# A change to a kernel

A Trainium2 kernel in raw Bass. Each change is traced through the code before it is run; then its result is given, and at the end why.

## The inputs

From the reference program:

~~~python
D_MODEL = 1024
BATCH = 1
SEQ = 256
DEPTH = 2
CHUNK = 64
N_A_LAYERS = DEPTH // 2
N_B_LAYERS = DEPTH - N_A_LAYERS
GMLP_BLOCK = 128
GMLP_WIDTH = D_MODEL
GMLP_GROUPS = 8
GMLP_GROUP_DIM = GMLP_WIDTH // GMLP_GROUPS
N_HEADS = 16
HEAD_DIM = D_MODEL // N_HEADS
LEFT_CHUNKS = 8
BAND = (LEFT_CHUNKS + 1) * CHUNK
PAD = LEFT_CHUNKS * CHUNK
REL_CLIP = 128
REL_SIZE = 2 * REL_CLIP + 1
D_FF = ((8 * D_MODEL // 3 + 127) // 128) * 128
CONV_WIDTH = 3
EPS = 1e-6
NEG_INF = -1e30
PLE_DIM = 256
SB_HEADS = 8
SB_HEAD_DIM = 64
SB_WIDTH = SB_HEADS * SB_HEAD_DIM
RW_HEADS = 8
RW_HEAD_DIM = 64
RW_WIDTH = RW_HEADS * RW_HEAD_DIM
RW_DECAY_LORA = 64
RW_AAA_LORA = 64
RW_GATE_LORA = 160
RW_GN_EPS = 64e-5
RW_IN = 3 * RW_WIDTH + RW_DECAY_LORA + RW_AAA_LORA + RW_GATE_LORA
HYB_IN = 3 * SB_WIDTH + RW_IN
HYB_OUT = SB_WIDTH + RW_WIDTH
MLA_HEADS = 16
MLA_NOPE = 64
MLA_ROPE = 32
MLA_V = 64
MLA_Q_RANK = 384
MLA_KV_RANK = 256
MLA_DOWN = MLA_Q_RANK + MLA_KV_RANK + MLA_ROPE
def setup_inputs(seed=0):
    out = dict(first_inputs(seed))
    for name, value in second_inputs(seed + 1).items():
        if name != "x":
            out[name + "_2"] = value
    return out
def setup_inputs(seed=0):
    import zlib
    import numpy as np
    out = dict(_drawn_inputs(seed))
    spreads = {}
    factors = {'a_v_norm_g': 5.007,
     'a_b_s': 7.592,
     'kv_norm_g': 8.0,
     'b_norm_g': 8.0,
     'f_conv_b': 5.26,
     'ffn_conv_b_2': 8.0,
     'ple_gate_norm_2': 5.866,
     'rw_a0_2': 4.227,
     'rw_k_k_2': 2.999,
     'rw_ln_w_2': 3.168,
     'rw_ln_b_2': 8.0,
     'mla_q_norm_2': 8.0,
     'mla_kv_norm_2': 5.198}
    for name, (base, spread) in spreads.items():
        noise = np.random.default_rng([zlib.crc32(name.encode()), seed]).standard_normal(out[name].shape)
        drawn = base * np.exp(spread * noise) if base else spread * noise
        out[name] = __import__('jax').numpy.asarray(drawn.astype(out[name].dtype))
    for name, factor in factors.items():
        out[name] = (out[name] * factor).astype(out[name].dtype)
    return out
~~~

## The kernel

This version passes the check below. Parts that the changes do not touch are left out, as marked.

~~~python
from contextlib import ExitStack
import numpy as np
import concourse.bass as bass
from concourse import mybir
F32 = mybir.dt.float32
F32R = mybir.dt.float32r
I32 = mybir.dt.int32
ALU = mybir.AluOpType
ACT = mybir.ActivationFunctionType
AX_X = mybir.AxisListType.X
P = 128
T = 256
D = 1024
KD = D // P
FF = 2816
KF = FF // P
PAIRS = KF // 2
# ... lines 18 to 55 left out
EARLY_AT = {n: i for i, n in enumerate(EARLY)}
# ... lines 57 to 60 left out
FOLD_AT = {n: i for i, n in enumerate(FOLDED)}
# ... lines 62 to 91 left out
def build(nc, stream, x_t, vecs, wst, bsp, rel, hyc, w0, lora, mlc, pos, p_t, out):
    with ExitStack() as ctx:
        def sem(name):
            return ctx.enter_context(nc.semaphore(name))
        def sb(name, shape, dt=F32, where=ctx):
            return where.enter_context(nc.sbuf_tensor(name, shape, dt))
# ... lines 98 to 110 left out
        with ExitStack() as ph:
            xt = sb("xt", [P, KD, T], where=ph)
            xA = sb("xA", [P, KD, 2, T], F32R, ph)
            with ExitStack() as f:
                hid = sb("hid", [P, KF, 2, T], F32R, f)
                up_acc = [sb(f"up_acc{i}", [P, 2, T], where=f) for i in range(2)]
# ... lines 117 to 180 left out
        ps = ctx.enter_context(nc.psum_tensor("ps", [P, 8, 512], F32))
        eye, ones = eye_ones[:, 0:P], eye_ones[:, P:2 * P]
        def half(bank, h):
            return ps[:, bank, T * h:T * h + T]
# ... lines 185 to 200 left out
        lo_made = sem("lo_made")
        chunk_used = sem("chunk_used")
# ... lines 203 to 210 left out
        rs_made = sem("rs_made")
        gate_half, tail_sq = sem("gate_half"), sem("tail_sq")
        fin_sq, fin_folded, fin_made, fin_mean, fin_scaled = [
            sem(n) for n in ("fin_sq", "fin_folded", "fin_made", "fin_mean", "fin_scaled")]
        xt_made = sem("xt_made")
        x_hi_made = sem("x_hi_made")
        x_lo_made = sem("x_lo_made")
        raw_hi = sem("raw_hi")
        raw_lo = sem("raw_lo")
        raw_scaled = sem("raw_scaled")
        dve_own = sem("dve_own")
        act_own = sem("act_own")
        up_lin, gate_lin = sem("up_lin"), sem("gate_lin")
        tap_done = sem("tap_done")
        up_conv, gate_conv = sem("up_conv"), sem("gate_conv")
        gate_on = sem("gate_on")
        prod_made = sem("prod_made")
        hid_hi, hid_lo = sem("hid_hi"), sem("hid_lo")
        down_bank = sem("down_bank")
        gm_evac, gm_sums, gm_std, gm_scaled, gm_mixed, gm_masked = [
            sem(n) for n in ("gm_evac", "gm_sums", "gm_std", "gm_scaled", "gm_mixed", "gm_masked")]
        qkv_evac, bias_ready = sem("qkv_evac"), sem("bias_ready")
        bias_landed = sem("bias_landed")
        scored, max_made, exp_made, prob_made, prob_turned, turned_copied, mixed = [
            sem(n) for n in ("scored", "max_made", "exp_made", "prob_made", "prob_turned", "turned_copied", "mixed")]
        o_hi, o_lo = sem("o_hi"), sem("o_lo")
        hy_landed, lora_landed = sem("hy_landed"), sem("lora_landed")
        hy_evac, hy_lin, hy_mixed = sem("hy_evac"), sem("hy_lin"), sem("hy_mixed")
        z_made, log_made, stick_made, after_made, arg_made, w_made, w_masked, sb_mixed, sb_hi, sb_lo = [
            sem(n) for n in ("z_made", "log_made", "stick_made", "after_made", "arg_made", "w_made", "w_masked",
                             "sb_mixed", "sb_hi", "sb_lo")]
# ... lines 242 to 263 left out
        def wait_mat(eng, i, n, but=None):
# ... lines 265 to 289 left out
        class Chunk:
            def __init__(self, first, it=None):
                self.first, self.it, self.slot = first, it, first % RING
            def count(self, more):
                return self.first + more if self.it is None else self.it * RING + (self.first + more)
            def landed(self):
                n = 16 * (self.first // RING + 1)
                return n if self.it is None else self.it * 16 + n
            def ahead(self):
                if self.it is None and self.first + AHEAD >= NCH:
                    return None
                return Chunk(self.first + AHEAD, self.it)
# ... lines 302 to 306 left out
        def wait_up(eng, g):
            if g in ends_chunk:
                eng.wait_ge(chunk_used, ends_chunk[g] + 1)
# ... lines 310 to 312 left out
        def _(sp):
# ... lines 314 to 328 left out
            def load(c):
                sp.wait_ge(lo_made, c + 1 - RING)
# ... lines 331 to 333 left out
            for (first, last), (then, _) in zip(LOOPED, LOOPED[1:]):
                with sp.Fori(first, last) as it:
                    for s in range(RING):
                        sp.wait_ge(lo_made, it * RING + (s + 1 - RING))
                        src = stream[bass.ds(it * RING + s, 1)].rearrange("a p n -> p (a n)")
# ... lines 339 to 346 left out
        def _(pool):
            def add_squares(n):
                pool.wait_ge(sq_made, 4 * n + 2)
                nc.gpsimd.tensor_tensor(xt[:, 0:2, :], xt[:, 0:2, :], xt[:, 2:4, :], ALU.add).then_inc(sq_added, 1)
                if n in FOLDED:
                    pool.wait_ge(sq_made, 4 * n + 3)
                    pool.wait_ge(sq_added, ADDED_BY[n] + 1)
                    nc.gpsimd.tensor_tensor(xt[:, 0:2, :], xt[:, 0:2, :], xt[:, 4:6, :], ALU.add).then_inc(sq_added, 1)
# ... lines 355 to 375 left out
            pool.wait_ge(hid_lo, 3 * PAIRS)
# ... lines 377 to 386 left out
        def _(act):
            own = Own(act, act_own)
            def split_hi(c):
# ... lines 390 to 392 left out
                at_least(act, chunk_used, c.count(1 - RING))
# ... lines 394 to 415 left out
            def root_norm(n):
                act.wait_ge(ss_summed, n + 1)
                inverse_root(rs[:], half(4, 0), D, rs_made)
# ... lines 419 to 433 left out
            def ffn(f, n):
                c0, base, both = C0[f"up{f}"], PAIRS * f, f < 2
                goff = KF if both else 0
                def linear(acc, bank, q, off):
                    for b in range(2):
                        j = 2 * q + b if isinstance(q, int) else q * 2 + b
                        last = nc.scalar.activation(acc[:, b, :], half(bank, b), ACT.Identity,
# ... lines 441 to 443 left out
                def gate(q, par):
                    act.wait_ge(gate_conv, q + (base + 1))
                    nc.scalar.activation(gate_acc[par][:], gate_acc[par][:],
                                         ACT.Silu if both else ACT.Gelu).then_inc(gate_on, 1)
                def round_hid(q, par):
                    act.wait_ge(prod_made, q + (base + 1))
                    nc.scalar.activation(rows(hid, q * 2, 2, 0), up_acc[par][:], ACT.Copy).then_inc(hid_hi, 1)
                def pair(q, par, cu, cg, first=False, second=False):
                    if second and f == 2:
                        gate(q - 1, 1 - par)
                        split_hi(cu.ahead())
                    elif not first:
                        split_hi(cu.ahead())
                        gate(q - 1, 1 - par)
                    if both:
                        act.wait_ge(chunk_used, cu.count(1))
                        if first:
                            act.wait_ge(raw_scaled, SCALED_AT[n] + 1)
                        if not (first or second):
                            act.wait_ge(hid_lo, q + (base - 1))
                        linear(up_acc[par], 2 * par, q, 0).then_inc(up_lin, 1)
                    gate_first = first and f == 2
                    if not gate_first:
                        split_hi(cg.ahead())
                    if not first:
                        round_hid(q - 1, 1 - par)
                    act.wait_ge(chunk_used, cg.count(1))
                    if first:
                        act.wait_ge(raw_scaled, SCALED_AT[n] + 2)
                    if not (first or second):
                        act.wait_ge(prod_made, q + (base - 1))
                    linear(gate_acc[par], 2 * par + 1, q, goff).then_inc(gate_lin, 1)
                    if gate_first:
                        split_hi(cg.ahead())
                nc.scalar.preload_act_table_set("silu_and_others" if both else "gelu_and_others")
                pair(0, 0, Chunk(c0), Chunk(c0 + 1), first=True)
                pair(1, 1, Chunk(c0 + 2), Chunk(c0 + 3), second=True)
                pair(2, 0, Chunk(c0 + 4), Chunk(c0 + 5))
                with act.Fori(0, (PAIRS - 3) // 2) as it:
                    for j in range(2):
                        pair(it * 2 + (3 + j), (3 + j) % 2, Chunk(c0 + 6 + 2 * j, it), Chunk(c0 + 7 + 2 * j, it))
                gate(PAIRS - 1, (PAIRS - 1) % 2)
                round_hid(PAIRS - 1, (PAIRS - 1) % 2)
                d0 = C0[f"dn{f}"]
                with act.Fori(0, 2) as it:
# ... lines 489 to 548 left out
            def gelu(g):
                act.wait_ge(chunk_used, g + 1)
# ... lines 551 to 587 left out
            def qkv_copy(g):
                act.wait_ge(chunk_used, C0["at_k"] + g + 1)
# ... lines 590 to 680 left out
            def hy_copy(g):
                act.wait_ge(chunk_used, c0 + g + 1)
# ... lines 683 to 812 left out
            def ple(i):
# ... lines 814 to 817 left out
                for b in range(4):
                    if b < 3:
                        act.wait_ge(e_done, 3 * i + b + 1)
                    else:
                        act.wait_ge(chunk_used, c0 + 1)
# ... lines 823 to 827 left out
                for g in range(4):
# ... lines 829 to 831 left out
                    elif i:
# ... lines 833 to 835 left out
                        act.wait_ge(chunk_used, c.count(1))
# ... lines 837 to 839 left out
                    act.wait_ge(chunk_used, c.count(1))
# ... lines 841 to 852 left out
            def split_nope_hi(c):
                act.wait_ge(raw_landed[c.slot], c.landed())
                act.wait_ge(chunk_used, c.count(1 - RING))
# ... lines 856 to 941 left out
        def _(dve):
            own = Own(dve, dve_own)
            def link(ins):
                own.mark(ins)
                own.wait()
            def split_lo(c):
                if c is None:
                    return
                dve.wait_ge(hi_made, c.count(1))
                nc.vector.tensor_tensor(w_lo[c.slot][:], raw[c.slot][:], w_hi[c.slot][:].bitcast(F32),
                                        ALU.subtract).then_inc(lo_made, 1)
            def root(n):
                dve.wait_ge(rs_made, n + 1)
            def fold_squares(n):
                dve.wait_ge(sq_made, 4 * n + 4)
                dve.wait_ge(sq_added, ADDED_BY[n] + 2)
                nc.vector.tensor_tensor(xt[:, 6:8, :], xt[:, 6:8, :], xt[:, 0:2, :], ALU.add).then_inc(sq_folded, 1)
            def refine(y, sums, width, tmp):
                link(nc.vector.tensor_tensor(tmp, y, y, ALU.mult))
                link(nc.vector.scalar_tensor_tensor(out=tmp, in0=sums, scalar=EPS * width, in1=tmp, op0=ALU.add, op1=ALU.mult))
                link(nc.vector.tensor_scalar(tmp, tmp, -0.5 / width, 1.5, ALU.mult, ALU.add))
                link(nc.vector.tensor_tensor(y, y, tmp, ALU.mult))
# ... lines 964 to 968 left out
            def rope_angles():
# ... lines 970 to 975 left out
                link(nc.vector.tensor_copy(ml_ang, ml_pos[:]))
                link(nc.vector.tensor_scalar(ml_ang, ml_ang, col("freq"), None, ALU.mult))
                link(nc.vector.tensor_scalar(ml_n, ml_ang, 1.0 / two_pi, col("turn"), ALU.mult, ALU.add))
                link(nc.vector.tensor_scalar(ml_n, ml_n, magic, None, ALU.add))
                link(nc.vector.tensor_scalar(ml_n, ml_n, magic, None, ALU.subtract))
                for c in (c1, c2, c3):
                    link(nc.vector.scalar_tensor_tensor(out=ml_ang, in0=ml_n, scalar=-c, in1=ml_ang, op0=ALU.mult, op1=ALU.add))
                link(nc.vector.tensor_scalar(ml_ang, ml_ang, col("phase"), None, ALU.add))
# ... lines 984 to 1002 left out
            def scale_early(n, i, c, bank):
                dve.wait_ge(chunk_used, c + 1)
                two = ps[:, bank, :].rearrange("p (b t) -> p b t", b=2)
                nc.vector.tensor_tensor(two, two, rs[:].unsqueeze(1).broadcast_to([P, 2, T]),
                                        ALU.mult).then_inc(raw_scaled, 1)
            def add_quarter(b, bank):
                nc.vector.tensor_tensor(hT[:, 2 * b:2 * b + 2, :], hT[:, 2 * b:2 * b + 2, :],
                                        ps[:, bank, :].rearrange("p (b t) -> p b t", b=2),
                                        ALU.add).then_inc(h_updated, 1)
            def add_projection(name, n, banks=(4, 5, 6, 7)):
                for g in range(4):
                    split_lo(Chunk(C0[name] + g).ahead())
                    dve.wait_ge(chunk_used, C0[name] + g + 1)
                    add_quarter(g, banks[g])
# ... lines 1017 to 1021 left out
            def ffn(f, n):
                c0, base, both = C0[f"up{f}"], PAIRS * f, f < 2
                goff = KF if both else 0
                nblk = 2 * KF if both else KF
                taps = 4 if both else 2
                tap0 = 4 * PAIRS * min(f, 2) + 2 * PAIRS * max(f - 2, 0)
                def convolve(acc, bank, q, off, nth):
                    for b in range(2):
                        j = q * 2 + b
                        nc.vector.scalar_tensor_tensor(out=acc[:, b, 2:T], in0=half(bank, b)[:, 0:T - 2],
                                                       scalar=dcol(f"cw{f}", j, off), in1=acc[:, b, 2:T],
                                                       op0=ALU.mult, op1=ALU.add).then_inc(tap_done, 1)
                    for b in range(2):
                        j = q * 2 + b
                        dve.wait_ge(tap_done, q * taps + (tap0 + nth + b + 1))
                        last = nc.vector.scalar_tensor_tensor(out=acc[:, b, 1:T], in0=half(bank, b)[:, 0:T - 1],
# ... lines 1038 to 1044 stand in the diff
                        up = up_acc[par][:]
                    else:
                        up = ps[:, 2 * par, :].rearrange("p (b t) -> p b t", b=2)
                        if isinstance(q, int) and q == 0:
# ... lines 1049 to 1060 stand in the diff
                            scale_early(n, i, c0 + i, i)
                    elif product_first:
                        product(q - 1, 1 - par)
                        split_lo(Chunk(c0 + 1).ahead())
                        split_lo(cu.ahead())
                    else:
                        split_lo(cu.ahead())
                    if both:
# ... lines 1069 to 1075 stand in the diff
                    convolve(gate_acc[par], 2 * par + 1, q, goff, taps - 2).then_inc(gate_conv, 1)
                    if not first:
                        rest_hid(q - 1, 1 - par)
# ... lines 1079 to 1087 stand in the diff
                with dve.Fori(0, 2) as it:
                    for s in range(RING):
                        split_lo(Chunk(d0 + s, it).ahead())
                if f == 2:
                    rope_angles()
                if f >= 2:
                    dve.wait_ge(p_hi, f - 1)
                    nc.vector.tensor_tensor(pl_x[:, :, 1, :], pl_in[:], pl_x[:, :, 0, :].bitcast(F32),
                                            ALU.subtract).then_inc(p_lo, 1)
                for s in range(8, PAIRS - 1):
                    split_lo(Chunk(d0 + s).ahead())
                for b in range(4):
                    if b < 3:
                        dve.wait_ge(down_bank, 3 * f + b + 1)
                    else:
                        dve.wait_ge(chunk_used, d0 + PAIRS)
# ... lines 1104 to 1110 left out
                if n + 1 == N_HY:
                    for b in (0, 4):
                        dve.wait_ge(sq_made, 4 * N_HY + b // 2 + 2)
                        own.mark(nc.vector.tensor_tensor(xt[:, b + 2:b + 4, :], xt[:, b + 2:b + 4, :], xt[:, b:b + 2, :],
                                                         ALU.add))
                    own.wait()
                    nc.vector.tensor_tensor(xt[:, 6:8, :], xt[:, 6:8, :], xt[:, 2:4, :], ALU.add).then_inc(sq_folded, 1)
                    dve.wait_ge(fin_sq, 4)
                    for i in (2, 3):
                        own.mark(nc.vector.tensor_tensor(slot[i][:, 0:2, :], slot[i][:, 0:2, :], slot[i][:, 2:4, :], ALU.add))
                    own.wait()
                    nc.vector.tensor_tensor(slot[2][:, 0:2, :], slot[2][:, 0:2, :], slot[3][:, 0:2, :],
                                            ALU.add).then_inc(fin_folded, 1)
                split_lo(Chunk(d0 + PAIRS - 1).ahead())
                if n + 1 == N_AT:
                    split_lo(Chunk(C0["at_k"]).ahead())
            def biased_max(a, m, bias, sign, by=None):
# ... lines 1128 to 1131 left out
                for i in range(2):
                    for t, (lo, hi) in enumerate(((0, P), (P, 384))):
                        n = 4 * m + 2 * i + t
                        last = nc.vector.tensor_tensor_reduce(pr[:, i, lo:hi], ps[:, 4 + i, lo:hi], bias(i, t), sign, 3e38,
                                                              ALU.add, ALU.min, st[:, 0, n:n + 1])
                if by is not None:
                    link(last)
# ... lines 1139 to 1143 left out
            def normalise(a, m):
                dve.wait_ge(exp_made, KD * a + m + 1)
                pr, st = probs[a][m % 3], stats[a]
                link(nc.vector.reciprocal(st[:, 2, 4 * m:4 * m + 4], st[:, 1, 4 * m:4 * m + 4]))
                for i in range(2):
                    for t, (lo, hi) in enumerate(((0, P), (P, 384))):
# ... lines 1150 to 1164 left out
            nc.vector.tensor_tensor(w_lo[0][:, KD * P:CHUNK], raw[0][:, KD * P:CHUNK], w_hi[0][:, KD * P:CHUNK].bitcast(F32),
                                    ALU.subtract).then_inc(lo_made, 1)
# ... lines 1167 to 1172 left out
            nc.vector.tensor_tensor(w_lo[1][:, KD * P:CHUNK], raw[1][:, KD * P:CHUNK], w_hi[1][:, KD * P:CHUNK].bitcast(F32),
                                    ALU.subtract).then_inc(lo_made, 1)
# ... lines 1175 to 1183 left out
            def v_sums(g):
                dve.wait_ge(gm_evac, g + 3)
                for t in range(2):
                    own.mark(nc.vector.tensor_tensor_reduce(
                        gm_junk[:], vnat[:, t, T * g:T * g + T], vnat[:, t, T * g:T * g + T], 1.0, 0.0, ALU.mult,
                        ALU.add, gm_sum[:, 4 * t + g:4 * t + g + 1]))
# ... lines 1190 to 1194 left out
            nc.vector.tensor_reduce(gm_rs[:, 2:4], gm_sum[:].rearrange("p (t g) -> p t g", t=2), AX_X,
                                    ALU.add).then_inc(gm_sums, 1)
# ... lines 1197 to 1199 left out
            for k in range(KD):
# ... lines 1201 to 1209 left out
                link(nc.vector.scalar_tensor_tensor(
                    out=xk, in0=half(4 + k // 2, k % 2).rearrange("p (n i) -> p n i", n=2), scalar=col("a_vnorm", k),
                    in1=bsb[:, k:k + 1, :].broadcast_to([P, 2, P]), op0=ALU.mult, op1=ALU.add))
# ... lines 1213 to 1273 left out
            link(nc.vector.tensor_tensor(col("at_norm0", 0, KD), col("fin1", 0, KD), col("at_norm0", 0, KD), ALU.mult))
# ... lines 1275 to 1277 left out
            link(nc.vector.scalar_tensor_tensor(out=rs[:], in0=half(4, 1), scalar=1.0 / D, in1=fin_rs[:], op0=ALU.mult,
# ... lines 1279 to 1281 left out
            nc.vector.tensor_scalar(om_mu[:], col("rw_mu", 0, 15), -1.0, 1.0, ALU.mult, ALU.add).then_inc(mu_ready, 1)
            root(N_HY)
            link(nc.vector.tensor_tensor(rs[:], rs[:], fin_rs[:], ALU.mult))
# ... lines 1285 to 1289 left out
            def logs(u):
# ... lines 1291 to 1294 left out
                link(nc.vector.scalar_tensor_tensor(out=sb_ls[u % 2][:], in0=z, scalar=0.0, in1=sb_l[u % 2][:],
                                                    op0=ALU.min, op1=ALU.subtract))
                link(nc.vector.tensor_tensor(sb_l[u % 2][:], sb_ls[u % 2][:], z, ALU.subtract))
                nc.vector.tensor_tensor(diagonal(sb_l[u % 2]), diagonal(sb_l[u % 2]), tri, ALU.mult).then_inc(log_made, 1)
            def add_after(u):
                dve.wait_ge(after_made, u + 1)
                nc.vector.tensor_tensor(sb_ls[u % 2][:], sb_ls[u % 2][:],
                                        ps[:, 4 + 2 * (u % 2):6 + 2 * (u % 2), 0:384], ALU.add).then_inc(arg_made, 1)
# ... lines 1303 to 1309 left out
            def shift(g):
                dve.wait_ge(hy_lin, g + 1)
                for b in range(2 if g < 7 else 1):
                    dst = mixed_block(2 * g + b)
                    last = nc.vector.scalar_tensor_tensor(out=dst[:, 1:T], in0=half(hy_bank(g), b)[:, 0:T - 1],
                                                          scalar=col("rw_mu", 2 * g + b), in1=dst[:, 1:T],
                                                          op0=ALU.mult, op1=ALU.add)
# ... lines 1317 to 1332 left out
            for t in range(2):
                dve.wait_ge(w_proj, t + 1)
                nc.vector.tensor_tensor(flat(3)[:, 512 * t:512 * t + 512], ps[:, 2 + t, :], w0b, ALU.add).then_inc(w_arg, 1)
# ... lines 1336 to 1344 left out
            link(nc.vector.tensor_tensor(slot[8][:], slot[8][:], slot[9][:], ALU.mult))
# ... lines 1346 to 1401 left out
            def with_eye(i, dst, factor):
                for b in range(2):
                    dve.wait_ge(mat_done, 2 * MADE_AT.get(i, i) + b + 1)
                    nc.vector.scalar_tensor_tensor(out=part(dst, b), in0=halves(i, b), scalar=float(factor),
                                                   in1=wide(eye64), op0=ALU.mult, op1=ALU.add).then_inc(mat_dve, 1)
# ... lines 1407 to 1418 left out
            for b in range(2):
                nc.vector.scalar_tensor_tensor(out=part(11, b), in0=part(10, b), scalar=-1.0, in1=wide(eye64),
                                               op0=ALU.mult, op1=ALU.add).then_inc(imdt_made, 1)
# ... lines 1422 to 1435 left out
            for c in range(NRCH):
# ... lines 1437 to 1442 left out
                if 1 <= c < 3:
                    dve.wait_ge(g_out, c)
                    for k in (2 * c - 2, 2 * c - 1):
                        nc.vector.scalar_tensor_tensor(out=slot[9][:, k, :], in0=slot[9][:, k, :], scalar=col("rw_lnb", k),
                                                       in1=slot[4][:, k, :], op0=ALU.add, op1=ALU.mult).then_inc(bonus_made, 1)
# ... lines 1448 to 1453 left out
                else:
                    link(nc.vector.tensor_tensor(states[c % 2], states[(c - 1) % 2], small(2), ALU.add))
# ... lines 1456 to 1466 left out
            for b in range(2):
# ... lines 1468 to 1470 left out
                link(nc.vector.tensor_tensor(y, y, slot[14][:, 2 * b:2 * b + 2, :], ALU.mult))
                nc.vector.tensor_tensor(y, y, slot[9][:, 2 * b:2 * b + 2, :], ALU.add).then_inc(ro_made, 1)
# ... lines 1473 to 1477 left out
            for g in range(4):
                if g == 1 or g == 2:
                    split_lo(Chunk(co + g).ahead())
                dve.wait_ge(chunk_used, co + g + 1)
# ... lines 1482 to 1495 left out
            def gate_tail(n):
                for b in range(2):
                    dve.wait_ge(g_on, 8 + b)
                    link(nc.vector.tensor_tensor(pl_sg[1][:, b, :], pl_sg[1][:, b, :], pl_e[:, 6 + b, :], ALU.mult))
                    link(nc.vector.tensor_tensor(hT[:, 6 + b, :], hT[:, 6 + b, :], pl_sg[1][:, b, :], ALU.add))
                    nc.vector.tensor_tensor(xt[:, 6 + b, :], hT[:, 6 + b, :], hT[:, 6 + b, :], ALU.mult).then_inc(tail_sq, 1)
                    gained(6 + b)
            def ple(i):
# ... lines 1504 to 1507 left out
                for evacs, to, by in ((2, 0, 2), (4, 4, 6), (4, 4, 0)):
# ... lines 1509 to 1511 left out
                    added = nc.vector.tensor_tensor(pl_sq[:, to:to + 2, :], pl_sq[:, to:to + 2, :],
                                                    pl_sq[:, by:by + 2, :], ALU.add)
# ... lines 1514 to 1523 left out
                for g in range(4):
# ... lines 1525 to 1531 left out
                    link(nc.vector.tensor_tensor(pl_sg[g % 2][:], pl_sg[g % 2][:], pl_e[:, 2 * g:2 * g + 2, :], ALU.mult))
                    nc.vector.tensor_tensor(hT[:, 2 * g:2 * g + 2, :], hT[:, 2 * g:2 * g + 2, :], pl_sg[g % 2][:],
                                            ALU.add).then_inc(h_updated, 1)
# ... lines 1535 to 1549 left out
            def split_nope_lo(c):
                dve.wait_ge(hi_made, c.count(1))
                nc.vector.tensor_tensor(packed(w_lo[c.slot]), nope(raw[c.slot]), packed(w_hi[c.slot]).bitcast(F32),
                                        ALU.subtract).then_inc(lo_made, 1)
# ... lines 1554 to 1558 left out
            def query_root():
                dve.wait_ge(c_rs, 2)
                y, tmp = ml_tok[:, 0:2], ml_tok[:, 4:6]
                link(nc.vector.tensor_tensor(tmp, y, y, ALU.mult))
                link(nc.vector.scalar_tensor_tensor(out=tmp, in0=ps[:, 4, 0:2], scalar=EPS * 384, in1=tmp, op0=ALU.add,
                                                    op1=ALU.mult))
                link(nc.vector.tensor_scalar(tmp, tmp, 0.5 / 384, -1.5, ALU.mult, ALU.add))
                link(nc.vector.tensor_tensor(y, y, tmp, ALU.mult))
# ... lines 1567 to 1650 left out
        def _(pe):
            def three(out, wh, wl, xh, xl, start, stop):
                nc.tensor.matmul(out, wh, xh, start=start, stop=False, skip_group_check=True)
                nc.tensor.matmul(out, wh, xl, start=False, stop=False, skip_group_check=True)
                return nc.tensor.matmul(out, wl, xh, start=False, stop=stop, skip_group_check=True)
            def three_natural(out, xh, xl, wh, wl, start, stop):
                nc.tensor.matmul(out, xh, wh, start=start, stop=False, skip_group_check=True)
                nc.tensor.matmul(out, xh, wl, start=False, stop=False, skip_group_check=True)
                return nc.tensor.matmul(out, xl, wh, start=False, stop=stop, skip_group_check=True)
            def plain(out, lhsT, rhs, start=True, stop=True):
                return nc.tensor.matmul(out, lhsT, rhs, start=start, stop=stop, skip_group_check=True)
            def weight(c, i, n=1):
                return w_hi[c.slot][:, P * i:P * (i + n)], w_lo[c.slot][:, P * i:P * (i + n)]
            def keep_clock(n, bank=6):
                for _ in range(n):
                    plain(ps[:, bank, 0:P], ones, ones)
# ... lines 1667 to 1690 left out
            def wide_chunk(c, bank, x, ready=None, between={}, blocks=2):
                if c not in in_halves:
                    pe.wait_ge(lo_made, c.count(1))
                for k in range(KD):
                    if k in between:
                        between[k]()
                    if ready is not None:
                        ready(k, x_hi_made)
                        for part in range(2):
                            for b in range(blocks):
                                plain(half(bank, b), weight(c, 2 * k + b)[part], x[:, k, 0, :],
                                      k == 0 and b == 0 and part == 0, False)
                        ready(k, x_lo_made)
                        for b in range(blocks):
                            last = plain(half(bank, b), weight(c, 2 * k + b)[0], x[:, k, 1, :], False, k == KD - 1)
                        continue
                    for b in range(blocks):
# ... lines 1708 to 1713 stand in the diff
                    if k in between:
                        between[k]()
                    if ready is not None:
                        ready(k, x_lo_made)
                    for t in range(2):
                        last = three_natural(half(bank, t), x[:, k, 0, P * t:P * t + P], x[:, k, 1, P * t:P * t + P],
                                             *weight(c, 2 * k, 2), k == 0 and t == 0, k == KD - 1)
                last.then_inc(chunk_used, 1)
            def x_ready(o):
                def ready(k, made):
                    for u, (lo, _) in enumerate(UNITS):
                        if lo == k:
                            pe.wait_ge(made, 5 * o + u + 1)
                return ready
            def early_ready(n):
                def ready(k, made):
                    if k % 2 == 0:
                        pe.wait_ge(raw_hi if made is x_hi_made else raw_lo, 4 * EARLY_AT[n] + k // 2 + 1)
                return ready
            def early_pair(n, ca, cb, at):
                x, ready = early_tile(n), early_ready(n)
                pe.wait_ge(lo_made, cb.count(1))
                for k in range(KD):
                    if k == at:
                        sum_folded(n)
                    ready(k, x_hi_made)
                    for bank, c in enumerate((ca, cb)):
                        for part in range(2):
                            for b in range(2):
                                plain(half(bank, b), weight(c, 2 * k + b)[part], x[:, k, 0, :],
                                      k == 0 and b == 0 and part == 0, False)
                    ready(k, x_lo_made)
                    for bank, c in enumerate((ca, cb)):
                        for b in range(2):
                            last = plain(half(bank, b), weight(c, 2 * k + b)[0], x[:, k, 1, :], False, k == KD - 1)
                        if k == KD - 1:
                            last.then_inc(chunk_used, 1)
# ... lines 1751 to 1760 stand in the diff
                def down(d, c, start=False, stop=False):
                    pe.wait_ge(lo_made, c.count(1))
                    pe.wait_ge(hid_lo, d + (base + 1))
                    for b in range(KD):
                        for k in range(2):
                            if isinstance(d, int):
                                xh, xl = hid[:, 2 * d + k, 0, :], hid[:, 2 * d + k, 1, :]
                            else:
                                xh, xl = [rows(hid, d * 2 + k, 1, i).rearrange("p a t -> p (a t)") for i in range(2)]
                            last = three(half(4 + b // 2, b % 2), *weight(c, KD * k + b), xh, xl,
                                         start and k == 0 and b % 2 == 0, stop and k == 1)
                        if stop and b % 2 and b < KD - 1:
                            last.then_inc(down_bank, 1)
# ... lines 1774 to 1783 stand in the diff
                    for s in range(RING):
                        down(it * RING + (1 + s), Chunk(d0 + 1 + s, it))
                down(9, Chunk(d0 + 9))
                down(10, Chunk(d0 + 10), stop=True)
            def project(name, x, ready):
                for g in range(4):
                    wide_chunk(Chunk(C0[name] + g), 4 + g, x, ready if g == 0 else None)
            pe.wait_ge(cleared, 1)
            for _ in range(12):
                plain(ps[:, 6, 0:P], wsT[:, 0, :], wsT[:, 0, :])
            pe.wait_ge(first_lo, 1)
            wide_chunk(in_halves[0], 0, xA, early_ready(N_GM), {4: lambda: pe.wait_ge(lo_made, 1)})
            pe.wait_ge(second_lo, 1)
            wide_chunk(in_halves[1], 1, xA, None, {4: lambda: pe.wait_ge(lo_made, 2)})
# ... lines 1798 to 1819 left out
            wide_chunk(Chunk(6), 2, xA)
            pe.wait_ge(gm_evac, 4)
            wide_chunk(Chunk(7), 3, xA, None, {2: spatial_mix})
# ... lines 1823 to 1825 left out
            def scores(m):
# ... lines 1827 to 1830 left out
                for i, r in enumerate(rows2):
                    plain(ps[:, 4 + i, 0:P], at_qT[r, m, 0:P], at_k[r, m, 0:P])
                for i, r in enumerate(rows2):
# ... lines 1834 to 1859 left out
            wide_chunk(Chunk(c0 + 2), 2, early_tile(N_AT))
            wide_chunk(Chunk(c0 + 3), 3, xB, x_ready(OUT_KV))
            pe.wait_ge(qkv_evac, 1)
            wide_chunk(Chunk(c0 + 4), 0, xA, x_ready(OUT_Q))
            pe.wait_ge(qkv_evac, 2)
            wide_chunk(Chunk(c0 + 5), 1, xA, None, {2: lambda: scores(0), 6: lambda: scores(1)})
            pe.wait_ge(qkv_evac, 5)
            wide_chunk(Chunk(c0 + 6), 0, xA, None, {4: lambda: turn(0, 0), 5: lambda: scores(2)})
            pe.wait_ge(qkv_evac, 6)
            wide_chunk(Chunk(c0 + 7), 1, xA, None, {2: lambda: turn(0, 1), 3: lambda: scores(3), 6: lambda: turn(0, 2)})
# ... lines 1870 to 1880 left out
            wide_chunk(Chunk(C0["at_o"]), 4, xA, ready_o, {2: lambda: mixes(6, 7)})
            for g in range(1, 4):
                wide_chunk(Chunk(C0["at_o"] + g), 4 + g, xA)
            ffn(1, N_FF1, OUT_FF1, xA)
            def stick_scores(u):
# ... lines 1886 to 1892 left out
                for i in range(2):
                    bank = 4 + 2 * (u % 2) + i
                    r = slice(64 * i, 64 * i + 64)
                    plain(ps[:, bank, 0:T], sb_k[r, u, 0:P], sb_q[r, u, :])
                    last = plain(ps[:, bank, T:384], sb_k[r, u, P:T], sb_q[r, u, P:T])
                last.then_inc(z_made, 1)
            def stick_after(u):
                pe.wait_ge(log_made, u + 1)
                for i in range(2):
                    bank = 4 + 2 * (u % 2) + i
                    plain(ps[:, bank, 0:384], h_after, sb_l[u % 2][:, i, :], stop=False)
                    last = plain(ps[:, bank, P:T], ones, sb_l[u % 2][:, i, T:384], start=False)
# ... lines 1905 to 1916 left out
            def head_sums(bank, src, mat_, signal, ready):
                for b in range(RBLK):
                    ready(b)
                    last = plain(half(bank + b // 2, b % 2), mat_, slot[src][:, b, :])
# ... lines 1921 to 1926 left out
            for g in range(14):
# ... lines 1928 to 1937 left out
                elif g < EARLY[N_HY][1]:
                    wide_chunk(Chunk(c0 + g), hy_bank(g), early_tile(N_HY))
                elif g >= 12:
                    natural_chunk(Chunk(c0 + g), hy_bank(g), xA, None, stick_in[g])
                else:
                    wide_chunk(Chunk(c0 + g), hy_bank(g), xA, x_ready(OUT_HY) if g == EARLY[N_HY][1] else None,
# ... lines 1944 to 1969 left out
            def product(i, lhs, rhs, needs, used=None):
                for b in range(2):
                    if i == 0 and b:
                        pe.wait_ge(hy_evac, 6)
                    for j, n in needs:
                        wait_mat(pe, j, n * (b + 1))
                    if i >= BESIDE + 4:
                        wait_mat(pe, i - 4, EVACS.get(i - 4, 1) * (b + 1))
                    elif i < BESIDE and 2 * i + b >= 3:
                        j, h = divmod(2 * i + b - 3, 2)
                        wait_mat(pe, j, EVACS.get(j, 1) * (h + 1))
                    for p in (2 * b, 2 * b + 1):
                        for c in range(NRCH):
                            at = ((p % 2) * NRCH + c) * RCH
                            for hf in range(2):
                                out = ps[64 * hf:64 * hf + 64, product_bank(i, b), at:at + RCH]
                                right = eye[64 * hf:64 * hf + 64, 64 * hf:64 * hf + 64] if rhs is None else tile(rhs, hf, p, c)
                                last = plain(out, tile(lhs, hf, p, c), right)
                    last.then_inc(mat_done, 1)
            pe.wait_ge(factors, 5)
            pe.wait_ge(hy_evac, 5)
            product(0, 4, None, ())
            stick_after(2)
            product(1, 1, None, ())
            stick_after(3)
            product(2, 2, None, ())
            stick_mix(2)
            product(3, 8, 4, ())
            product(4, 4, 8, ())
            stick_mix(3)
            product(5, 1, 8, ())
            product(6, 4, 0, ())
            product(7, 1, 0, ())
            wait_mat(pe, 4, 4)
            product(8, 10, 7, ((3, 1), (4, 2)))
            product(9, 7, 10, ((3, 1), (4, 2)))
# ... lines 2006 to 2008 left out
            product(11, 2, 11, ((8, 1),))
            product(10, 4, 1, ((8, 1), (9, 1)))
            product(13, 10, 7, ((10, 1), (11, 1)))
            product(12, 7, 10, ((10, 1), (11, 1)))
            product(14, 15, 2, ((13, 1),))
            product(15, 2, 15, ((13, 1),))
            product(16, 10, 4, ((14, 1), (15, 1)))
            product(17, 4, 10, ((14, 1), (15, 1)))
            product(18, 2, 11, ((16, 1), (17, 1)))
            product(19, 7, 1, ((14, 1), (12, 1)))
            product(20, 15, 10, ((16, 1), (19, 1)))
# ... lines 2020 to 2026 left out
            def out_rows(g, k):
                for b in range(2):
                    last = three(half(4 + g, b), *weight(co[g], 2 * k + b), xB[:, k, 0, :], xB[:, k, 1, :],
# ... lines 2030 to 2051 left out
            for c in range(NRCH):
# ... lines 2053 to 2057 left out
                elif c:
                    if c == 2:
                        pe.wait_ge(lo_made, co[3].count(1))
# ... lines 2061 to 2095 left out
            for g in range(4):
# ... lines 2097 to 2100 left out
                last.then_inc(chunk_used, 1)
            ffn(2, N_FF2, OUT_FF2)
            def last_gate(n, c):
                pe.wait_ge(lo_made, c.count(1))
                pe.wait_ge(h_updated, 4 * n + 1)
                for b, out in enumerate((half(5, 0), half(1, 0))):
# ... lines 2107 to 2110 left out
                    last.then_inc(chunk_used if b else gate_half, 1)
            def ple(i):
# ... lines 2113 to 2115 left out
                pe.wait_ge(lo_made, c.count(1))
# ... lines 2117 to 2124 left out
                last.then_inc(chunk_used, 1)
# ... lines 2126 to 2153 left out
            for m in range(KD):
                c = Chunk(C0["ml_k"] + m // 4)
                if m % 4 == 0:
                    pe.wait_ge(lo_made, c.count(1))
# ... lines 2158 to 2173 left out
                last.then_inc(chunk_used if m % 4 == 3 else up_done, 1)
            c = Chunk(C0["ml_v"])
            pe.wait_ge(lo_made, c.count(1))
            for i in range(4):
# ... lines 2178 to 2182 left out
                last.then_inc(chunk_used if i == 3 else up_done, 1)
            def q_pair(m):
# ... lines 2185 to 2191 left out
                for i in range(6 * m, 6 * m + 6):
                    (h, k), c = divmod(i, 3), Chunk(C0["ml_q"] + i // 16)
                    if i % 16 == 0:
                        pe.wait_ge(lo_made, c.count(1))
                    last = three(half(m % 2, h % 2), *weight(c, i % 16), xA[:, k, 0, :], xA[:, k, 1, :],
                                 k == 0 and h % 2 == 0, k == 2)
                    if i % 16 == 15:
                        last.then_inc(chunk_used, 1)
# ... lines 2200 to 2247 left out
            pe.wait_ge(lo_made, Chunk(C0["ml_o"]).count(1))
# ... lines 2249 to 2254 left out
            pe.wait_ge(lo_made, Chunk(C0["ml_o"] + 1).count(1))
# ... lines 2256 to 2268 left out
            for k in (6, 7):
                for g in range(2):
                    last = o_rows(g, (k,))
                    if k == 7:
                        last.then_inc(chunk_used, 1)
# ... lines 2274 to 2289 left out
def _paired(w):
    up, gate = _by_columns(w[:, :FF]), _by_columns(w[:, FF:])
# ... lines 2292 to 2299 left out
    after = (i[:, None] > i[None, :])
# ... lines 2301 to 2392 left out
~~~

## The check

Each version is built for the chip and then run in the instruction-level simulator with its race detector on. The run must end, and the outputs must be finite and agree with the reference within bounds. A version can fail by a data race, a semaphore race, a deadlock, NaN or inf, wrong values, a read of memory that it has not written, or a refusal by the build. The simulator fills memory that was never written with NaN and refuses most reads of bytes that still belong to an earlier tile.

## Change 1, to the kernel above

~~~diff
--- before.py
+++ after.py
@@ -1038,7 +1038,7 @@
                                                               scalar=dcol(f"cw{f}", j, off + nblk),
                                                               in1=acc[:, b, 1:T], op0=ALU.mult, op1=ALU.add)
                     return last
-                def product(q, par):
+                def product(q, par, split=False):
                     dve.wait_ge(gate_on, q + (base + 1))
                     if both:
                         dve.wait_ge(up_conv, q + (base + 1))
@@ -1049,12 +1049,16 @@
                             dve.wait_ge(raw_scaled, SCALED_AT[n] + 1)
                         if not isinstance(q, int) or q >= 2:
                             dve.wait_ge(hid_lo, q + (base - 1))
+                        if split:
+                            banks = ps[:, 2 * par:5 + par:4 - par, :]
+                            link(nc.vector.tensor_reduce(up_acc[par][:], banks.rearrange("p b (i t) -> p b t i", i=2), AX_X, ALU.add))
+                            up = up_acc[par][:]
                     nc.vector.tensor_tensor(up_acc[par][:], up, gate_acc[par][:], ALU.mult).then_inc(prod_made, 1)
                 def rest_hid(q, par):
                     dve.wait_ge(hid_hi, q + (base + 1))
                     nc.vector.tensor_tensor(rows(hid, q * 2, 2, 1), up_acc[par][:], rows(hid, q * 2, 2, 0).bitcast(F32),
                                             ALU.subtract).then_inc(hid_lo, 1)
-                def pair(q, par, cu, cg, first=False, second=False):
+                def pair(q, par, cu, cg, first=False, second=False, split=False):
                     product_first = second and f == 2
                     if first:
                         for i in range(2):
@@ -1069,7 +1073,7 @@
                         dve.wait_ge(up_lin, q + (base + 1))
                         convolve(up_acc[par], 2 * par, q, 0, 0).then_inc(up_conv, 1)
                     if not (first or product_first):
-                        product(q - 1, 1 - par)
+                        product(q - 1, 1 - par, split)
                     if not (first and f == 2):
                         split_lo(cg.ahead())
                     dve.wait_ge(gate_lin, q + (base + 1))
@@ -1079,9 +1083,13 @@
                 pair(0, 0, Chunk(c0), Chunk(c0 + 1), first=True)
                 pair(1, 1, Chunk(c0 + 2), Chunk(c0 + 3), second=True)
                 pair(2, 0, Chunk(c0 + 4), Chunk(c0 + 5))
-                with dve.Fori(0, (PAIRS - 3) // 2) as it:
+                with dve.Fori(0, (PAIRS - 3) // 2 - (not both)) as it:
                     for j in range(2):
-                        pair(it * 2 + (3 + j), (3 + j) % 2, Chunk(c0 + 6 + 2 * j, it), Chunk(c0 + 7 + 2 * j, it))
+                        pair(it * 2 + (3 + j), (3 + j) % 2, Chunk(c0 + 6 + 2 * j, it), Chunk(c0 + 7 + 2 * j, it),
+                             split=not both)
+                if not both:
+                    pair(9, 1, Chunk(c0 + 18), Chunk(c0 + 19), split=True)
+                    pair(10, 0, Chunk(c0 + 20), Chunk(c0 + 21))
                 product(PAIRS - 1, (PAIRS - 1) % 2)
                 rest_hid(PAIRS - 1, (PAIRS - 1) % 2)
                 d0 = C0[f"dn{f}"]
@@ -1708,6 +1716,14 @@
                         last = three(half(bank, b), *weight(c, 2 * k + b), x[:, k, 0, :], x[:, k, 1, :],
                                      k == 0 and b == 0, k == KD - 1)
                 last.then_inc(chunk_used, 1)
+            def split_chunk(c, banks, x):
+                pe.wait_ge(lo_made, c.count(1))
+                for k in range(KD):
+                    for b, bank in enumerate(banks):
+                        wh, wl = weight(c, 2 * k + b)
+                        plain(ps[:, bank, :], wh, x[:, k].rearrange("p i t -> p (i t)"), k == 0, False)
+                        last = plain(half(bank, 0), wl, x[:, k, 0, :], False, k == KD - 1)
+                last.then_inc(chunk_used, 1)
             def natural_chunk(c, bank, x, ready=None, between={}):
                 pe.wait_ge(lo_made, c.count(1))
                 for k in range(KD):
@@ -1751,10 +1767,13 @@
             def ffn(f, n, o, x=xB):
                 c0, base, both = C0[f"up{f}"], PAIRS * f, f < 2
                 up_used = up_conv if both else prod_made
-                def pair(q, par, cu, cg, ready=None):
+                def pair(q, par, cu, cg, ready=None, split=False):
                     if ready is None:
                         pe.wait_ge(up_used, q + (base - 1))
-                    wide_chunk(cu, 2 * par, x, ready)
+                    if split:
+                        split_chunk(cu, (2 * par, 4 + par), x)
+                    else:
+                        wide_chunk(cu, 2 * par, x, ready)
                     if ready is None:
                         pe.wait_ge(gate_conv, q + (base - 1))
                     wide_chunk(cg, 2 * par + 1, x)
@@ -1774,10 +1793,16 @@
                     last.then_inc(chunk_used, 1)
                 early_pair(n, Chunk(c0), Chunk(c0 + 1), 4)
                 pair(1, 1, Chunk(c0 + 2), Chunk(c0 + 3), x_ready(o))
-                pair(2, 0, Chunk(c0 + 4), Chunk(c0 + 5))
-                with pe.Fori(0, (PAIRS - 3) // 2) as it:
+                if not both:
+                    pe.wait_ge(rs_made, n + 1)
+                pair(2, 0, Chunk(c0 + 4), Chunk(c0 + 5), split=not both)
+                with pe.Fori(0, (PAIRS - 3) // 2 - (not both)) as it:
                     for j in range(2):
-                        pair(it * 2 + (3 + j), (3 + j) % 2, Chunk(c0 + 6 + 2 * j, it), Chunk(c0 + 7 + 2 * j, it))
+                        pair(it * 2 + (3 + j), (3 + j) % 2, Chunk(c0 + 6 + 2 * j, it), Chunk(c0 + 7 + 2 * j, it),
+                             split=not both)
+                if not both:
+                    pair(9, 1, Chunk(c0 + 18), Chunk(c0 + 19))
+                    pair(10, 0, Chunk(c0 + 20), Chunk(c0 + 21))
                 d0 = C0[f"dn{f}"]
                 down(0, Chunk(d0), start=True)
                 with pe.Fori(0, 2) as it:
~~~

### Trace

1. The diff, hunk by hunk.
 - DVE `product` gains `split`. When set, a `tensor_reduce` reads banks `2*par:5+par:4-par` and writes `up_acc[par]`, through `link` (semaphore `dve_own`). The multiply then takes `up_acc[par]`.
 - DVE `pair` passes `split` to `product(q - 1, ...)`.
 - The DVE loop runs one trip less for f >= 2; pairs 9 and 10 are written out.
 - PE gains `split_chunk`: 512-column matmuls into two banks, then `wl` into half 0.
 - PE `pair` chooses `split_chunk` on banks `(2*par, 4+par)`.
 - PE waits `rs_made` before pair 2, splits pair 2, loops once less, and writes out pairs 9 and 10.

2. Do both sides split the same pairs? PAIRS = 11, so the loop has (11-3)//2 - 1 = 3 trips, q = 3..8. PE splits q = 2 and q = 3..8. DVE pairs 3..8 with `split` consume products 2..7, and `pair(9, 1, ..., split=True)` consumes product 8. DVE pair 10 and the tail consume products 9 and 10 unsplit. The sets agree at 2..8.

3. Are the banks the same? For par 0 the slice is 0:5:4, banks 0 and 4; for par 1 it is 2:6:3, banks 2 and 5. PE writes (0, 4) and (2, 5). Gate banks 1 and 3 stay apart. The rearranged view is [P, 2, 256, 2], reduced over its last axis to [P, 2, 256], the shape of `up_acc`. One PSUM tensor input with an fp32 SBUF output is legal for VectorE.

4. Is the arithmetic right? With k = 0, `wh` against `x[:, k]` starts the whole bank: half 0 gets wh·xh and half 1 gets wh·xl. Then `wl`·xh adds to half 0. Summing the halves gives the three terms of `three`. The Trainium skill's page on PSUM says a `first_mm` clears the bits of one bank over the written quadrants; each block has a bank to itself, so neither start harms the other. Output and moving operand are 512 wide, the stated limit. Half 1 never gets stop=True, but the same page says `last_mm` has no observable effect, and `plain` passes `skip_group_check=True`.

5. Can PE overwrite bank 4 or 5 early? Bank 4 half 0 holds the sum of squares that `root_norm` reads; pair 2 now follows `pe.wait_ge(rs_made, n + 1)`. The sum needs updated h, so the preceding projection reads of banks 4 and 5 come earlier through that chain. The ends of `inverse_root` and of some earlier bank users are left out. The wait needs only `ss_summed` from the early pair already issued, so no printed cycle arises.

6. Can a later split overwrite an unread sum? Pair q waits `prod_made >= base + q - 1`, meaning product q-2 has ended. Pair 4 waits base+3, so product 2 has read banks 0 and 4; pair 8 waits base+7, so product 6 has. That holds provided product follows its reduce.

7. Can `down` start in bank 4 before product 8 read it? Besides its chunk's `lo_made`, `down(0)` waits only `hid_lo >= base+1`. PE pair 10 ahead of it waits `prod_made >= base+9`, which includes product 8. Pair 9's wait covers product 7 and bank 5. This is why 9 and 10 stay unsplit, and it closes.

8. Chunk numbers: the old trip 3 gave c0+6+12 = c0+18 for q = 9 and c0+20 for q = 10, if RING is 4 as two pairs of two chunks require. The unrolled calls name c0+18..c0+21, so slots and counts match. ACT keeps its four trips with the same absolute semaphore counts.

9. Does the reduce overwrite `up_acc[par]` too early? Product q waits `hid_lo >= base + q - 1`, so `rest_hid(q-2)` ended, and that waited `hid_hi`, so ACT's rounding ended too. The new write stands after that wait.

10. Is the reduce ordered before the multiply that reads it? Both are on DVE. The skill's page on VectorE warns that the DRAIN does not make a same-engine read after write safe, so the order rests on `link`: `own.mark(ins)` then `own.wait()`. Neither call takes a trip number, and here both stand inside `dve.Fori`. The body of `Own` is left out; its use in straight-line code, with no argument for a count, points to a count kept while the program is written.

11. Run with count C before the loop, on that reading. The body is traced once with two links: j = 0 waits C+1, j = 1 waits C+2. Trip 0: reduce 2 raises C to C+1 and the wait is real; reduce 3 likewise to C+2. Trip 1: reduce 4 will make C+3, but its wait still asks C+1, already met. The multiply of product 4 can then read and rewrite `up_acc[0]` with nothing ordering it after the reduce. Trip 2 is the same with C+4 standing at its start.

12. Does another wait cover it? Between the reduce and the `tensor_tensor` stands only `up = up_acc[par][:]`. The `gate_on` and `hid_lo` waits stand before the reduce. No other instruction intervenes.

13. After the loop the semaphore is at C+6 while the traced count is C+2. Product 8 waits C+3, already met, and the later `link` chains, `rope_angles` among them, are four behind. The kernel's other looped same-engine order, `tap_done`, is counted explicitly: `q * taps + (tap0 + nth + b + 1)`. That sets an explicit trip term where `link` has none.

14. Weighing. Bank reuse, split sets, chunk counts and arithmetic close. The first access left open is the multiply reading `up_acc[par]` behind a looped `link`: from trip 1 its wait is stale, if `Own` keeps a plain count. The detector would meet an unordered write and read of SBUF on DVE before wrong values could be compared. A data race is the forecast; the unseen body of `Own` is the reservation.

Verdict before the run: it fails with a data race (chance of passing: 33 in 100).

### Result

The version failed with a data race.

~~~text
RaceCondition: Single-core race (core 0)
READ(up_acc0) without proper synchronization with prior op WRITE(up_acc0) which is DVE instruction #838, but this READ is only synchronized with DVE instructions through #835.
Prior Instruction I-3973 : DVE TensorReduce wait:S[hid_lo]>=R[DVE_tmp_3970] out=[dt.float32@up_acc0_set:[[512, 128], [1, 512]]] in=[dt.float32@ps_set:[[4096, 128], [2048, 2], [1, 256], [256, 2]]] op=AluOpType.add axis=AxisListType.X  update:S[dve_own]++1
Current Instruction I-3975 : DVE TensorTensor wait:S[dve_own]>=59 out=[dt.float32@up_acc0_set:[[512, 128], [1, 512]]] in=[dt.float32@up_acc0_set:[[512, 128], [1, 512]], dt.float32@gate_acc0_set:[[512, 128], [1, 512]]] op=AluOpType.mult  update:S[prod_made]++1
~~~

## Trying a fix

Steps 11 and 12 found it: the `TensorReduce` I-3973 writes `up_acc0`, while the `TensorTensor` I-3975 waits `dve_own>=59`, a fixed count already met, and is synchronized only through #835, short of #838. The looped `link` needs an explicit trip count, which a semaphore of its own supplies.

~~~diff
--- before.py
+++ after.py
@@ -223,4 +223,5 @@
         up_lin, gate_lin = sem("up_lin"), sem("gate_lin")
         tap_done = sem("tap_done")
+        up_summed = sem("up_summed")
         up_conv, gate_conv = sem("up_conv"), sem("gate_conv")
         gate_on = sem("gate_on")
@@ -1052,5 +1053,7 @@
                         if split:
                             banks = ps[:, 2 * par:5 + par:4 - par, :]
-                            link(nc.vector.tensor_reduce(up_acc[par][:], banks.rearrange("p b (i t) -> p b t i", i=2), AX_X, ALU.add))
+                            nc.vector.tensor_reduce(up_acc[par][:], banks.rearrange("p b (i t) -> p b t i", i=2), AX_X,
+                                                    ALU.add).then_inc(up_summed, 1)
+                            dve.wait_ge(up_summed, q + (7 * (f - 2) - 1))
                             up = up_acc[par][:]
                     nc.vector.tensor_tensor(up_acc[par][:], up, gate_acc[par][:], ALU.mult).then_inc(prod_made, 1)
~~~

Products 2 to 8 make seven sums per split `ffn`, so product q waits q - 1 plus 7 for each earlier split `ffn`: exactly its own reduce, in every trip. No next increment can precede that wait, and `dve_own` no longer drifts. The risks are one more semaphore, a left-out reader of banks 4 or 5, and the second split `ffn`, which the failed run likely never reached. These weigh less than the closed fault. Chance of passing: 86 in 100.

The patched version passed the check.

The run confirms under the check, with the patched version not run on a chip, that a wait advancing with `q` orders each multiply after its own reduce, and that banks 4 and 5 bring no other fault there. The patch cures the fault: `up_summed` counts one reduce per split product, and the wait asks for no more than that. It gives up one semaphore and no part of the change. No other printed `link` stands in a `dve.Fori`.

## Why change 1 failed

The rule comes from the code and the message: a wait in a loop for work of its own trip, on a semaphore that keeps counting up, needs a threshold that advances with the trip. Before the change, `product` for `f >= 2` read `up` straight from PSUM and wrote `up_acc[par]` only with its multiply, so that multiply had no DVE write of `up_acc[par]` of its own trip to wait for.

On a chip (not run) the reported pair is unclear. The Trainium skill says DRAIN does not make same-engine read after write safe, but its measured stale reads are a `[P,1]` scalar and a tile's tail, not a whole tile streamed from its head. The drifted later `link` waits add risk.

The trace in hindsight. The forecast was right, for the real cause. Steps 10 and 11 decided it, and both hold. Step 13 names `tap_done` as the other looped same-engine order, where `hid_lo` and `up_conv` are also made and awaited on DVE, each with a threshold that carries `q`. Its totals recount: seven reduces against a count grown by three leave later waits four behind. Steps 10, 11, 13 and 14 rested on a guess about `Own`, whose body is left out; the immediate in the message settles that its wait carries no trip term. Step 5 leaned on left-out lines around `inverse_root`; the patched version keeps those bank choices, which settles that doubt under the check. The point that failed was the multiply's read of `up_acc[par]` behind its reduce, not step 6's bank reuse. No second fault showed.

To carry over. When a same-engine ordering helper whose count is kept while the program is written is moved into a hardware loop, check that its wait threshold carries the loop index, and that its count still matches the semaphore after the loop.
